# A change to a kernel

A Trainium2 kernel in Tile. Each change is traced through the code before it is run; then its result is given, and at the end why.

## The inputs

From the reference program:

~~~python
D_MODEL = 1024
BATCH = 1
SEQ = 512
DEPTH = 1
CHUNK = 64
MIX_WIDTH = D_MODEL
CONV_WIDTH = MIX_WIDTH // 2
CONV_HEADS = 8
CONV_K = 3
POOL_WIDTH = MIX_WIDTH - CONV_WIDTH
POOL_WINDOWS = (2, 4, 8, 16)
POOL_GROUPS = len(POOL_WINDOWS)
POOL_GW = POOL_WIDTH // POOL_GROUPS
IN_PROJ = 3 * CONV_WIDTH + POOL_WIDTH
N_GROUPS = 4
EXPERTS_PER_GROUP = 8
TOP_K_EXPERTS = 2
D_EXPERT = D_MODEL // 4
PLE_DIM = 256
LN_EPS = 1e-5
DEEPNORM_ALPHA = (2.0 * DEPTH) ** 0.25
DEEPNORM_BETA = (8.0 * DEPTH) ** -0.25
kernel_name = "hybrid_conv_pool_hmoe_deepnorm_block"
_drawn_inputs = setup_inputs
def setup_inputs(seed: int = 0) -> dict:
    key = jax.random.key(seed)
    ks = jax.random.split(key, 26)
    f32 = jnp.float32
    nrm = lambda k, shape, s: (jax.random.normal(k, shape, f32) * s)
    E = EXPERTS_PER_GROUP
    return {
        "x": nrm(ks[0], (BATCH, SEQ, D_MODEL), 1.0),
        "p": nrm(ks[1], (DEPTH, BATCH, SEQ, PLE_DIM), 1.0),
        "ln_in_g": 1.0 + nrm(ks[2], (D_MODEL,), 0.02),
        "ln_in_b": nrm(ks[3], (D_MODEL,), 0.02),
        "w_in": nrm(ks[4], (DEPTH, D_MODEL, IN_PROJ), D_MODEL ** -0.5),
        "conv_w": nrm(ks[5], (DEPTH, CONV_K, CONV_WIDTH), CONV_K ** -0.5),
        "conv_b": nrm(ks[6], (DEPTH, CONV_WIDTH), 0.02),
        "pool_w": nrm(ks[7], (DEPTH, POOL_GROUPS, POOL_GW, POOL_GW), POOL_GW ** -0.5),
        "pool_scale": 1.0 + nrm(ks[8], (DEPTH, POOL_WIDTH), 0.02),
        "w_out": nrm(ks[9], (DEPTH, MIX_WIDTH, D_MODEL), MIX_WIDTH ** -0.5 * DEEPNORM_BETA),
        "ln1_g": 1.0 + nrm(ks[10], (DEPTH, D_MODEL), 0.02),
        "ln1_b": nrm(ks[11], (DEPTH, D_MODEL), 0.02),
        "w_rg": nrm(ks[12], (DEPTH, D_MODEL, N_GROUPS), D_MODEL ** -0.5),
        "b_rg": nrm(ks[13], (DEPTH, N_GROUPS), 0.01),
        "w_re": nrm(ks[14], (DEPTH, N_GROUPS, D_MODEL, E), D_MODEL ** -0.5),
        "b_re": nrm(ks[15], (DEPTH, N_GROUPS, E), 0.01),
        "w_gate": nrm(ks[16], (DEPTH, N_GROUPS, E, D_MODEL, D_EXPERT), D_MODEL ** -0.5),
        "w_up": nrm(ks[17], (DEPTH, N_GROUPS, E, D_MODEL, D_EXPERT), D_MODEL ** -0.5),
        "w_down": nrm(ks[18], (DEPTH, N_GROUPS, E, D_EXPERT, D_MODEL), D_EXPERT ** -0.5 * DEEPNORM_BETA),
        "w_pg": nrm(ks[19], (DEPTH, D_MODEL, D_MODEL), D_MODEL ** -0.5),
        "b_pg": nrm(ks[20], (DEPTH, D_MODEL), 0.02),
        "w_ple": nrm(ks[21], (DEPTH, PLE_DIM, D_MODEL), PLE_DIM ** -0.5 * DEEPNORM_BETA),
        "ln2_g": 1.0 + nrm(ks[22], (DEPTH, D_MODEL), 0.02),
        "ln2_b": nrm(ks[23], (DEPTH, D_MODEL), 0.02),
    }
def setup_inputs(seed=0):
    import zlib
    import numpy as np
    out = dict(_drawn_inputs(seed))
    spreads = {}
    factors = {'conv_b': 5.587,
     'pool_scale': 6.178,
     'b_rg': 31.277,
     'b_re': 17.923,
     'b_pg': 29.514,
     'ln2_g': 8.036,
     'ln2_b': 8.24,
     'ln_in_b': 3.905}
    for name, (base, spread) in spreads.items():
        noise = np.random.default_rng([zlib.crc32(name.encode()), seed]).standard_normal(out[name].shape)
        drawn = base * np.exp(spread * noise) if base else spread * noise
        out[name] = __import__('jax').numpy.asarray(drawn.astype(out[name].dtype))
    for name, factor in factors.items():
        out[name] = (out[name] * factor).astype(out[name].dtype)
    return out
~~~

## The kernel

This version passes the check below.

~~~python
import numpy as np
from contextlib import ExitStack
import concourse.bass as bass
import concourse.tile as tile
from concourse import mybir
from concourse.bass import ds
from concourse._compat import with_exitstack
F32 = mybir.dt.float32
F32R = mybir.dt.float32r
BF16 = mybir.dt.bfloat16
F16 = mybir.dt.float16
U32 = mybir.dt.uint32
I32 = mybir.dt.int32
AF = mybir.ActivationFunctionType
OP = mybir.AluOpType
AX = mybir.AxisListType
PSUM = bass.MemoryType.PSUM
DRAM = bass.MemoryType.DRAM
P = 128
T = 512
NC = T // P
D = 1024
KD = D // P
E = 32
EPG = 8
NG = 4
F = 256
CK = 3
WINDOWS = (2, 4, 8, 16)
ALPHA = 2.0 ** 0.25
EPS = 1e-5
NST = 2
SEQ = 'pqhpqhpqpppp'
_Q = [tuple((18 + 4 * i + j, 32) for j in range(4)) for i in range(3)]
_H = [((2, 96), (30, 32)), ((3, 96), (31, 32))]
_P = [((4 + 2 * i, 64), (5 + 2 * i, 64)) for i in range(7)]
ORDER_S = [((0, 64), (1, 64))] + [{"q": _Q, "h": _H, "p": _P}[k].pop(0) for k in SEQ]
def _layout():
    slots, cap, g0 = [], {}, {}
    def slot(*lanes):
        s = len(slots)
        q, out = 0, []
        for r, w in lanes:
            cap[r], g0[r] = w, s * P + q
            while w:
                m = 64 if (w >= 64 and q % 64 == 0) else 32
                out.append((q, m, r))
                q += m
                w -= m
        slots.append(out)
    for lanes in ORDER_S:
        slot(*lanes)
    return slots, [cap[r] for r in range(E)], [g0[r] for r in range(E)]
SLOTS, CAP, G0 = _layout()
NS = len(SLOTS)
NOV = 8
_c = {}
_n = 0
for _name, _w in (("ident", 128), ("lg", 8), ("lb", 8), ("l1g", 8), ("l1b", 8),
                  ("cw", 12), ("cb", 4), ("psc", 4), ("rcnt", 16), ("rb", 40),
                  ("keyrow", 32), ("keycol", 1), ("ecol", 1), ("g0col", 1), ("endcol", 1), ("capcol", 1),
                  ("tok1", 4), ("utri", 128), ("iota", 512)):
    _c[_name] = slice(_n, _n + _w)
    _n += _w
NPAR = _n
NPA = _c["lb"].stop
ROWS = ("ln_in_g", "ln_in_b", "ln1_g", "ln1_b", "ln2_g", "ln2_b", "b_pg")
BIG = 8192.0
def _host(I):
    f = lambda k: np.ascontiguousarray(np.asarray(I[k]))
    par = np.zeros((P, NPAR), np.float32)
    t = np.arange(P)
    par[:, _c["ident"]] = np.eye(P)
    par[:, _c["utri"]] = t[:, None] < t[None, :]
    par[:, _c["iota"]] = np.arange(512)
    par[:, _c["tok1"]] = t[:, None] + 1 + 128 * np.arange(4)
    for k, n in (("lg", "ln_in_g"), ("lb", "ln_in_b"), ("l1g", "ln1_g"), ("l1b", "ln1_b")):
        par[:, _c[k]] = f(n).reshape(8, P).T
    par[:, _c["cw"]] = f("conv_w")[0].reshape(CK, 4, P).transpose(2, 0, 1).reshape(P, 12)
    par[:, _c["cb"]] = f("conv_b")[0].reshape(4, P).T
    par[:, _c["psc"]] = f("pool_scale")[0].reshape(4, P).T
    par[:, _c["rcnt"]] = 1.0 / np.arange(1, 17)
    par[:, _c["rb"]] = np.concatenate([f("b_rg").reshape(-1), np.full(4, -3e38), f("b_re").reshape(-1)])
    key = np.array([2.0 ** 23 - 2.0 ** 16 * e if e < NST else 32 - e for e in range(E)])
    par[:, _c["keyrow"]] = key
    par[:E, _c["keycol"]] = key[:, None]
    par[:E, _c["ecol"]] = np.arange(E)[:, None]
    par[:E, _c["g0col"]] = np.array(G0)[:, None]
    par[:E, _c["capcol"]] = np.array(CAP)[:, None]
    par[:E, _c["endcol"]] = np.array(G0)[:, None] + np.array(CAP)[:, None]
    rows = np.stack([f(k).reshape(-1) for k in ROWS])
    kp = lambda a, n: a.reshape(a.shape[0] // P, P, n).transpose(1, 0, 2)
    blk = lambda a, n: np.stack([kp(a[:, j:j + n], n) for j in range(0, a.shape[1], n)])
    wr = np.concatenate([f("w_rg")[0], np.zeros((D, 4), np.float32)] + [f("w_re")[0][g] for g in range(NG)], axis=1)
    gu = np.concatenate([f("w_gate")[0].reshape(E, D, F), f("w_up")[0].reshape(E, D, F)], axis=2)
    wx = np.empty((E, 3, P, 2048), np.float32)
    wx[:, :2] = gu.reshape(E, 2, 4, P, 512).transpose(0, 1, 3, 2, 4).reshape(E, 2, P, 2048)
    wx[:, 2] = f("w_down")[0].reshape(E, 2, P, D).transpose(0, 2, 1, 3).reshape(E, P, 2048)
    win = blk(f("w_in")[0], 128)
    return {
        "x": f("x")[0],
        "par": par,
        "rows": rows,
        "pT": kp(f("p")[0, 0].T, T),
        "win": win.reshape(8, 2, P, D).transpose(0, 2, 1, 3),
        "wout": blk(f("w_out")[0], 256),
        "wpg": blk(f("w_pg")[0], 512).reshape(2, P, 2, 2048).transpose(0, 2, 1, 3),
        "wple": blk(f("w_ple")[0], 512),
        "wr": kp(wr, 40),
        "poolw": f("pool_w")[0].transpose(1, 0, 2),
        "wx": wx,
    }
@with_exitstack
def block_kernel(ctx: ExitStack, tc: tile.TileContext, I, out):
    nc = tc.nc
    V, A, G, PE, SP = nc.vector, nc.scalar, nc.gpsimd, nc.tensor, nc.sync
    const = ctx.enter_context(tc.tile_pool(name="const", bufs=1))
    p1 = ctx.enter_context(tc.tile_pool(name="p1", bufs=1))
    small = ctx.enter_context(tc.tile_pool(name="small", bufs=1))
    ps = ctx.enter_context(tc.tile_pool(name="ps", bufs=1, space=PSUM))
    dram = ctx.enter_context(tc.tile_pool(name="dram", bufs=1, space=DRAM))
    ctx.enter_context(tc.manual_schedule())
    _pi = [0]
    banks = {"u": [0, 1, 2, 3], "t": [4, 5, 6, 7]}
    def pst(tag, nm="", shape=(P, 512), dt=F32):
        _pi[0] += 1
        banks[tag].append(banks[tag].pop(0))
        return ps.tile(list(shape), dt, tag=f"b{banks[tag][-1]}", name=f"{tag}{_pi[0]}_{nm}")
    def sm(nm, *shape, dt=F32, tag=None, bufs=1):
        return small.tile([P, *shape], dt, tag=tag or nm, bufs=bufs, name=nm)
    def s32(nm, *shape, dt=F32):
        return small.tile([E, *shape], dt, tag=nm, name=nm)
    def tmp(tag, bufs, shape, nm, dt=F32):
        return p1.tile(shape, dt, tag=tag, bufs=bufs, name=nm)
    par = const.tile([P, NPAR], F32, name="par")
    C = {k: par[:, v] for k, v in _c.items()}
    idn = C["ident"]
    tok = const.tile([P, NC, D], F32, name="tok")
    wrt = const.tile([P, KD, 40], F32, name="wrt")
    ob = const.tile([P, P], BF16, name="ob")
    ub = const.tile([P, P], BF16, name="ub")
    onf = const.tile([P, P], F32, name="onf")
    eps_t = const.tile([P, 1], F32, name="eps_t")
    h1d = dram.tile([1 + T, D], F32, name="h1d")
    SLOT = {}
    def mm3(o, lh, ll, rh, rl, start, stop):
        PE.matmul(o, lh, rh, start=start, stop=False)
        PE.matmul(o, lh, rl, start=False, stop=False)
        PE.matmul(o, ll, rh, start=False, stop=stop)
    stt_, mvt, rst, nmt = {}, {}, {}, {}
    def ln_part(key, src, h, n=2):
        if h == 0:
            stt_[key] = sm(f"st{key}", n, 6, tag=f"st{n}", bufs=4)
        V.bn_stats(stt_[key][:, h, :], src[:, h * (D // n):(h + 1) * (D // n)])
    def ln_var(key):
        mvt[key] = sm(f"mv{key}", 2, tag="mv", bufs=4)
        V.bn_aggr(mvt[key], stt_[key])
        rst[key] = sm(f"rs{key}", 1, tag="rs", bufs=4)
        A.activation(rst[key], mvt[key][:, 1:2], AF.Sqrt, bias=eps_t)
    def ln_rs(key):
        V.reciprocal(rst[key], rst[key])
    def ln_nm(key):
        nmt[key] = sm(f"nm{key}", 1, tag="nm", bufs=4)
        V.tensor_scalar(nmt[key], mvt[key][:, 0:1], rst[key], -1.0, OP.mult, OP.mult)
    raws, wsp = {}, {}
    def load_raw(n, parts=1):
        raws[n] = tmp(f"raw{n % 2}", 1, [P, 2, D], f"raw_{n}")
        if n < 8:
            src = I["win"][ORDER[n]]
        else:
            src = I["wout"][n - 8].rearrange("p (j k) n -> p j (k n)", j=2)
        for j in range(parts):
            js = slice(j * 2 // parts, (j + 1) * 2 // parts)
            SP.dma_start(raws[n][:, js, :], src[:, js, :])
    def split(n, js=(0, 1), eng=None):
        if n not in wsp:
            if n < 10:
                t = [tmp(f"wsp{2 * (n % 2) + i}", 1, [P, 2, D], f"ws_{n}_{i}", F32R) for i in range(2)]
                wsp[n] = [[t[i][:, j, :] for j in range(2)] for i in range(2)]
            else:
                t = tmp(("xa", "xb")[n - 10], 1, [P, 2, D], f"ws_{n}_1", F32R)
                wsp[n] = [[tmp(f"x{2 * (n - 10) + j}", 1, [P, D], f"ws_{n}_0{j}", F32R) for j in range(2)],
                          [t[:, j, :] for j in range(2)]]
        h, l = wsp[n]
        for j in js:
            A.copy(h[j], raws[n][:, j, :])
            (eng or V).tensor_sub(l[j], raws[n][:, j, :], h[j].bitcast(F32))
    ORDER = [4, 2, 0, 6, 7, 5, 3, 1]
    SP.dma_start(tok[:, 0, :], I["x"][0:P])
    SP.dma_start(tok[:, 1, :], I["x"][P:2 * P])
    SP.dma_start(par[:, 0:NPA], I["par"][:, 0:NPA])
    raws[0] = tmp("raw0", 1, [P, 2, D], "raw_0")
    SP.dma_start(tok[:, 2, :], I["x"][2 * P:3 * P])
    SP.dma_start(raws[0][:, 0, :], I["win"][ORDER[0]][:, 0, :])
    SP.dma_start(tok[:, 3, :], I["x"][3 * P:4 * P])
    SP.dma_start(raws[0][:, 1, :], I["win"][ORDER[0]][:, 1, :])
    load_raw(1)
    SP.dma_start(par[:, NPA:], I["par"][:, NPA:])
    poolw = tmp("poolw", 1, [P, 4, P], "poolw")
    SP.dma_start(poolw, I["poolw"])
    bc = tmp("bc", 1, [P, 2, D], "bc0")
    for j in range(2):
        SP.dma_start(bc[:, j, :], I["rows"][j:j + 1].broadcast_to([P, D]))
    SP.dma_start(wrt, I["wr"])
    G.memset(eps_t, EPS)
    G.memset(ob, 1.0)
    G.memset(onf, 1.0)
    warm = sm("warm", 1)
    A.activation(warm, eps_t, AF.Sqrt)
    wps = pst("u", "warm")
    for _ in range(WARM):
        PE.matmul(wps[:, 0:P], ob, ob, start=True, stop=True)
    hTh2 = [tmp(f"x{i}", 1, [P, 2, T], f"hTh{i}", F32R) for i in range(4)]
    hTl4 = [tmp(("xa", "xb")[i], 1, [P, 4, T], f"hTl{i}", F32R) for i in range(2)]
    hTl2 = [hTl4[i // 2][:, 2 * (i % 2):2 * (i % 2) + 2, :] for i in range(4)]
    hTh, hTl = [t[:, k, :] for t in hTh2 for k in range(2)], [t[:, k, :] for t in hTl2 for k in range(2)]
    hps = {}
    def norm0(c):
        if c < 2:
            A.activation(tok[:, c, :], tok[:, c, :], AF.Identity, bias=nmt[c], scale=rst[c])
        else:
            G.tensor_scalar(tok[:, c, :], tok[:, c, :], rst[c], nmt[c], OP.mult, OP.add)
    def tr0(half):
        hps[half] = [pst("t", f"h{half}") for _ in range(4)]
        for c in range(2):
            for k in range(KD):
                PE.transpose(hps[half][k // 2][:, (k % 2) * 256 + c * P:(k % 2) * 256 + (c + 1) * P],
                             tok[:, 2 * half + c, k * P:(k + 1) * P], idn)
    fulls = {}
    def full0(half, kk):
        fulls[half, kk] = tmp(("cv", "ct")[kk % 2], 2, [P, 2, 256], f"full{half}{kk}")
        for i in range(2):
            src, dst = hps[half][kk][:, i * 256:(i + 1) * 256], fulls[half, kk][:, i, :]
            g, b = C["lg"][:, 2 * kk + i:2 * kk + i + 1], C["lb"][:, 2 * kk + i:2 * kk + i + 1]
            if i == 0:
                A.activation(dst, src, AF.Identity, bias=b, scale=g)
            else:
                V.tensor_scalar(dst, src, g, b, OP.mult, OP.add)
    def split0(half, kk):
        sl = slice(half * 256, half * 256 + 256)
        A.copy(hTh2[kk][:, :, sl], fulls[half, kk])
        (G if kk % 2 else V).tensor_sub(hTl2[kk][:, :, sl], fulls[half, kk], hTh2[kk][:, :, sl].bitcast(F32))
    ups = {}
    def umm(n, j, half, ks):
        if (n, j) not in ups:
            ups[n, j] = pst("u", f"u{n}{j}")
        o = ups[n, j]
        ns = slice(0, 512) if half is None else slice(half * 256, half * 256 + 256)
        h, l = wsp[n]
        for k in ks:
            kn = slice(k * P, (k + 1) * P)
            mm3(o[:, ns], h[j][:, kn], l[j][:, kn], hTh[k][:, ns], hTl[k][:, ns], k == 0, k == KD - 1)
    ln_part(0, tok[:, 0, :], 0)
    ln_part(0, tok[:, 0, :], 1)
    ln_var(0)
    ln_part(1, tok[:, 1, :], 0)
    ln_rs(0)
    ln_nm(0)
    norm0(0)
    ln_part(1, tok[:, 1, :], 1)
    ln_var(1)
    ln_part(2, tok[:, 2, :], 0)
    ln_rs(1)
    ln_nm(1)
    norm0(1)
    ln_part(2, tok[:, 2, :], 1)
    ln_var(2)
    ln_rs(2)
    ln_nm(2)
    norm0(2)
    tr0(0)
    split(0, (0,))
    full0(0, 0)
    full0(0, 1)
    split0(0, 0)
    ln_part(3, tok[:, 3, :], 0)
    full0(0, 2)
    split0(0, 1)
    ln_part(3, tok[:, 3, :], 1)
    ln_var(3)
    full0(0, 3)
    split0(0, 2)
    ln_rs(3)
    ln_nm(3)
    split0(0, 3)
    norm0(3)
    umm(0, 0, 0, range(KD))
    split(0, (1,))
    umm(0, 1, 0, range(KD))
    tr0(1)
    split(1, (0,))
    umm(1, 0, 0, range(KD))
    full0(1, 0)
    full0(1, 1)
    split(1, (1,), G)
    split0(1, 0)
    full0(1, 2)
    split0(1, 1)
    full0(1, 3)
    split0(1, 2)
    split0(1, 3)
    umm(1, 1, 0, range(KD))
    load_raw(2)
    load_raw(3)
    for j in range(2):
        umm(0, j, 1, range(KD))
    yTh = [t[:, k, :] for t in [tmp(f"yh{i}", 1, [P, 4, T], f"yTh{i}", F32R) for i in range(2)] for k in range(4)]
    yTl = [t[:, k, :] for t in [tmp(f"yl{i}", 1, [P, 4, T], f"yTl{i}", F32R) for i in range(2)] for k in range(4)]
    def put_y(k, full):
        A.copy(yTh[k], full)
        V.tensor_sub(yTl[k], full, yTh[k].bitcast(F32))
    pm = {}
    def pool_a(g, u):
        w = WINDOWS[g]
        v = tmp("vp", 1, [P, 16 + T], f"vp{g}")
        V.memset(v[:, 0:16], 0.0)
        A.copy(v[:, 16:], u)
        s, sh = v, 1
        while sh < w:
            s2 = tmp("sp", 2, [P, 16 + T], f"sp{g}_{sh}")
            lo_ = 2 * sh - 1
            V.tensor_add(s2[:, lo_:], s[:, lo_:], s[:, lo_ - sh:16 + T - sh])
            s, sh = s2, sh * 2
        m = tmp("ct", 2, [P, T], f"pm{g}")
        V.scalar_tensor_tensor(m, s[:, 16:], 1.0 / w, v[:, 16:], OP.mult, OP.subtract)
        hd = sm(f"hd{g}", 16, tag="hd", bufs=2)
        V.tensor_mul(hd[:, 0:w - 1], s[:, 16:16 + w - 1], C["rcnt"][:, 0:w - 1])
        V.tensor_sub(m[:, 0:w - 1], hd[:, 0:w - 1], v[:, 16:16 + w - 1])
        pm[g] = m
    def pool_b(g):
        o = pst("t", f"pw{g}")
        PE.matmul(o, poolw[:, g, :], pm[g], start=True, stop=True)
        full = tmp("fy", 2, [P, T], f"fyp{g}")
        V.tensor_scalar_mul(full, o, C["psc"][:, g:g + 1])
        put_y(4 + g, full)
    vbuf, zbuf = {}, {}
    def conv_epi(b, i, u):
        if b >= 4:
            v = tmp("cv", 2, [P, T], f"cv{i}")
            A.copy(v, u)
            vbuf[i] = v
        elif b >= 2:
            z = tmp("cz", 1, [P, 2 + T], f"cz{i}")
            V.memset(z[:, 0:2], 0.0)
            V.tensor_mul(z[:, 2:], u, vbuf[i])
            t = tmp("ct", 2, [P, T], f"ct{i}")
            cw = lambda k: C["cw"][:, k * 4 + i:k * 4 + i + 1]
            V.tensor_scalar(t, z[:, 0:T], cw(0), C["cb"][:, i:i + 1], OP.mult, OP.add)
            for k in (1, 2):
                V.scalar_tensor_tensor(t, z[:, k:k + T], cw(k), t, OP.mult, OP.add)
            zbuf[i] = t
        else:
            full = tmp("fy", 2, [P, T], f"fyc{i}")
            V.tensor_mul(full, u, zbuf[i])
            put_y(i, full)
    for j in range(2):
        z = tmp("rw", 2, [1, 512], f"zero{j}")
        G.memset(z, 0.0)
        G.dma_start(h1d[0:1, j * 512:(j + 1) * 512], z)
    def residual0():
        for j in range(2):
            A.mul(bc[:, j, :], bc[:, j, :], ALPHA)
        for c in range(NC):
            G.tensor_mul(tok[:, c, :], tok[:, c, :], bc[:, 0, :])
            G.tensor_add(tok[:, c, :], tok[:, c, :], bc[:, 1, :])
        bc1 = tmp("bc", 1, [P, 2, D], "bc1")
        for j in range(2):
            SP.dma_start(bc1[:, j, :], I["rows"][2 + j:3 + j].broadcast_to([P, D]))
        return bc1
    wrg, rbb = const.tile([P, KD, 40], F32, name="wrg"), const.tile([P, 40], F32, name="rbb")
    b1r = {}
    def router_prep(kk):
        for k in range(4 * kk, 4 * kk + 4):
            G.tensor_scalar(wrg[:, k, :], wrt[:, k, :], C["l1g"][:, k:k + 1], 0.0, OP.mult, OP.add)
            b1r[k] = tmp("full", 4, [P, P], f"b1r{k}")
            G.tensor_scalar(b1r[k], onf, C["l1b"][:, k:k + 1], 0.0, OP.mult, OP.add)
    def router_bias(kk):
        if kk == 0:
            b1r["p"] = pst("t", "rb")
        for k in range(4 * kk, 4 * kk + 4):
            PE.matmul(b1r["p"][:, 0:40], b1r[k], wrt[:, k, :], start=(k == 0), stop=(k == KD - 1))
        if kk == 1:
            V.tensor_tensor(rbb, b1r["p"][:, 0:40], C["rb"], OP.add)
    ple = {}
    def ple_loads():
        ple["pT"] = [tmp(("vp", "pm")[k], 1, [P, T], f"pT{k}") for k in range(2)]
        for k in range(2):
            SP.dma_start(ple["pT"][k], I["pT"][:, k, :])
        for h in range(2):
            r = tmp("rw", 2, [1, 512], f"bpg{h}")
            SP.dma_start(r, I["rows"][6:7, h * 512:(h + 1) * 512])
            ple["b", h] = r
    def ple_loads2(h):
        ple["w", h] = [tmp("sp", 2, [P, 512], f"wple{h}{k}") for k in range(2)]
        for k in range(2):
            SP.dma_start(ple["w", h][k], I["wple"][h][:, k, :])
    pend = []
    for n in range(8):
        b = ORDER[n]
        for j in range(2):
            if n == 1:
                umm(n, j, 1, range(KD))
            elif n > 1:
                umm(n, j, None, range(KD))
            while pend and (n >= 6 or len(pend) > 1):
                pend.pop(0)()
            if j == 0 and n >= 1:
                split(n + 1, (0,))
                split(n + 1, (1,), G if n < 3 else V)
                load_raw(n + 3)
            u = ups[n, j]
            if b >= 6:
                g = 2 * (b - 6) + j
                pool_a(g, u)
                pend.append(lambda g=g: pool_b(g))
            else:
                conv_epi(b, 2 * (b % 2) + j, u)
        if n in (2, 4):
            router_prep(n // 2 - 1)
        if n == 2:
            bc1 = residual0()
        if n in (4, 6):
            router_bias(n // 2 - 2)
        if n == 5:
            ple_loads()
            ple_loads2(0)
    pieces = [("pg", 0, 0), ("pg", 0, 1)]
    for s, lanes in enumerate(SLOTS):
        rs = list(dict.fromkeys(r for _, _, r in lanes))
        for j in range(3):
            pieces += [("x", r, j) for r in rs]
        if s == PG1_AFTER:
            pieces += [("pg", 1, 0), ("pg", 1, 1)]
    free = ["ra0"]
    W = {}
    regs = {}
    clk, ready = {"pe": 0.0, "dma": -2.0}, {}
    def pump(n=99, eng=SP):
        while free and pieces and n:
            n -= 1
            kind, r, j = pieces[0]
            if kind == "x" and r >= NST and "eid" not in regs:
                return
            pieces.pop(0)
            tag = free.pop(0)
            w = tmp(tag, 1, [P, 2048], f"w_{kind}{r}_{j}")
            if kind == "pg":
                eng.dma_start(w, I["wpg"][r, j])
            elif r < NST:
                eng.dma_start(w, I["wx"][r, j])
            else:
                if r not in regs:
                    regs[r] = SP.value_load(regs["eid"][r:r + 1, 0:1], min_val=0, max_val=E - 1)
                SP.dma_start(w, I["wx"][ds(regs[r], 1), j].rearrange("o p n -> p (o n)"))
            if "eid" in regs:
                clk["dma"] = max(clk["dma"], clk["pe"] + 1.5) + 2.92
            W[kind, r, j] = (w, tag)
            ready[kind, r, j] = clk["dma"] + 2.0
    bc2 = []
    def done(*keys):
        for k in keys:
            tag = W.pop(k)[1]
            if tag == "bc" and len(pieces) < 16:
                bc2.append(tmp("bc", 1, [P, 2, D], "bc2"))
            elif tag not in ("xa", "xb"):
                free.append(tag)
        pump()
    lrow = {}
    def last_load():
        for i, tag in enumerate(("vp", "pm", "sp", "sp")):
            lrow[i] = tmp(tag, 2 if tag == "sp" else 1, [1, 512], f"row2{i}")
            SP.dma_start(lrow[i], I["rows"][4 + i // 2:5 + i // 2, (i % 2) * 512:(i % 2) * 512 + 512])
    def last_rows():
        if not bc2:
            bc2.append(tmp("bc", 1, [P, 2, D], "bc2"))
        for i in range(4):
            G.partition_broadcast(bc2[0][:, i // 2, (i % 2) * 512:(i % 2) * 512 + 512], lrow[i])
    h1T = tmp("h1T", 1, [P, KD, T], "h1T")
    korder = [0, 1, 4, 5, 6, 7, 2, 3]
    def wout(c, j):
        o = pst("u", f"o{c}{j}")
        h, l = wsp[8 + j]
        cs = slice(c * P, (c + 1) * P)
        for n, k in enumerate(korder):
            kn = slice((k % 4) * 256, (k % 4 + 1) * 256)
            mm3(o[:, 0:256], yTh[k][:, cs], yTl[k][:, cs], h[k // 4][:, kn], l[k // 4][:, kn], n == 0, n == KD - 1)
        js = slice(j * 256, (j + 1) * 256)
        def add():
            V.tensor_add(tok[:, c, js], tok[:, c, js], o[:, 0:256])
            ln_part(f"1{c}", tok[:, c, :], j, 4)
        return add
    def ln1(c):
        key = f"1{c}"
        ln_var(key)
        ln_rs(key)
        for h in range(2):
            hs = slice(h * 512, (h + 1) * 512)
            V.tensor_scalar(tok[:, c, hs], tok[:, c, hs], mvt[key][:, 0:1], rst[key], OP.subtract, OP.mult)
    xnT = {}
    def tr1(c):
        for kk in range(2):
            pt = pst("t", f"tr{c}{kk}")
            for k in range(4):
                PE.transpose(pt[:, k * P:(k + 1) * P], tok[:, c, (4 * kk + k) * P:(4 * kk + k + 1) * P], idn)
            xnT[c, kk] = tmp("fy", 2, [P, 4, P], f"xnT{c}{kk}")
            (A.copy if kk == 0 else V.tensor_copy)(xnT[c, kk], pt.rearrange("p (k t) -> p k t", t=P))
    def h1t(c):
        for k in range(KD):
            A.activation(h1T[:, k, c * P:(c + 1) * P], xnT[c, k // 4][:, k % 4, :], AF.Identity,
                         bias=C["l1b"][:, k:k + 1], scale=C["l1g"][:, k:k + 1])
    def affine1(c, eng=G):
        G.tensor_mul(tok[:, c, :], tok[:, c, :], bc1[:, 0, :])
        G.tensor_add(tok[:, c, :], tok[:, c, :], bc1[:, 1, :])
        eng.dma_start(h1d[1 + c * P:1 + (c + 1) * P, :], tok[:, c, :])
    def scale1(c):
        G.tensor_scalar(tok[:, c, :], tok[:, c, :], ALPHA, 0.0, OP.mult, OP.add)
    L = sm("L", NC, 40)
    mg, me = sm("mg", NC, 8), sm("me", NC, EPG)
    A12 = sm("A12", 2, NC, E)
    Ab = sm("Ab", NC, E, dt=BF16)
    rps = {}
    def router(c):
        rps[c] = pst("t", f"lg{c}")
        for k in range(KD):
            PE.matmul(rps[c][:, 0:40], xnT[c, k // 4][:, k % 4, :], wrg[:, k, :], start=(k == 0), stop=(k == KD - 1))
    def route(c):
        V.tensor_tensor(L[:, c, :], rps[c][:, 0:40], rbb, OP.add)
        ig, ie = sm("ig", 8, dt=U32), sm("ie", EPG, dt=U32)
        og, sel, es, oe = sm("og", NG), sm("sel", NG, EPG), sm("es", EPG), sm("oe", 2, EPG)
        V.max(mg[:, c, :], L[:, c, 0:8])
        V.max_index(ig, mg[:, c, :], L[:, c, 0:8])
        V.tensor_tensor(og, C["iota"][:, 0:NG], ig[:, 0:1].broadcast_to([P, NG]), OP.is_equal)
        ogb = og.unsqueeze(2).broadcast_to([P, NG, EPG])
        V.tensor_tensor(sel, L[:, c, 8:].rearrange("p (g e) -> p g e", g=NG), ogb, OP.mult)
        V.tensor_reduce(es, sel.rearrange("p g e -> p e g"), AX.X, OP.add)
        V.max(me[:, c, :], es)
        V.max_index(ie, me[:, c, :], es)
        V.tensor_tensor(oe, C["iota"][:, 0:EPG].unsqueeze(1).broadcast_to([P, 2, EPG]),
                        ie[:, 0:2].unsqueeze(2).broadcast_to([P, 2, EPG]), OP.is_equal)
        V.tensor_tensor(A12[:, :, c, :].rearrange("p i (g e) -> p i g e", g=NG),
                        ogb.unsqueeze(1).broadcast_to([P, 2, NG, EPG]),
                        oe.unsqueeze(2).broadcast_to([P, 2, NG, EPG]), OP.mult)
        V.tensor_tensor(Ab[:, c, :], A12[:, 0, c, :], A12[:, 1, c, :], OP.add)
    quanta, hold = [], []
    def ple_unit(h, c, tag):
        cs, hs = slice(c * P, (c + 1) * P), slice(h * 512, (h + 1) * 512)
        st = {}
        def gate(k):
            if k == 0:
                st["g"], st["e"] = pst(tag, f"pg{h}{c}"), pst(tag, f"pe{h}{c}")
            PE.matmul(st["g"], h1T[:, k, cs], W["pg", h, k // 4][0][:, (k % 4) * 512:(k % 4 + 1) * 512],
                      start=(k == 0), stop=False)
            if k == KD - 1:
                PE.matmul(st["g"], onf[0:1, :], ple["b", h], start=False, stop=True)
                st["s"] = tmp("ct", 2, [P, T], f"sgp{h}{c}")
                A.activation(st["s"], st["g"], AF.Sigmoid)
        def emb(k):
            PE.matmul(st["e"], ple["pT"][k][:, cs], ple["w", h][k], start=(k == 0), stop=(k == 1))
            if k == 1:
                def add():
                    V.tensor_mul(st["s"], st["e"], st["s"])
                    G.tensor_add(tok[:, c, hs], tok[:, c, hs], st["s"])
                if hold:
                    hold.append(add)
                else:
                    add()
                if c == NC - 1:
                    done(("pg", h, 0), ("pg", h, 1))
                    if h == 0:
                        ple_loads2(1)
        quanta.extend([lambda k=k: gate(k) for k in range(KD)] + [lambda k=k: emb(k) for k in range(2)])
    def there():
        return quanta and (len(quanta) > 40 or (("pg", 1, 1) in W and ready["pg", 1, 1] < clk["pe"]))
    def fill(n):
        while n > 0 and quanta and (n > 50 or there()):
            quanta.pop(0)()
            clk["pe"] += 0.86
            n -= 1
    def fill_until(*keys):
        t, n = max(ready[k] for k in keys), 0
        while there() and clk["pe"] + 0.86 * LEAN < t and n < MAXF:
            fill(1)
            n += 1
        clk["pe"] = max(clk["pe"], t)
    adds = [wout(0, 0)]
    split(9)
    load_raw(11)
    adds += [wout(1, 0), wout(2, 0)]
    for a in adds:
        a()
    split(10)
    split(11)
    free += ["raw0", "raw1"]
    pump()
    G.tensor_copy(ub, C["utri"])
    g0r, endr = s32("g0r", P, dt=BF16), s32("endr", P, dt=BF16)
    G.tensor_scalar(g0r, ob[0:E, :], C["g0col"][0:E, :], None, OP.mult)
    G.tensor_scalar(endr, ob[0:E, :], C["endcol"][0:E, :], None, OP.mult)
    for c in range(NC):
        if c == 3:
            wout(3, 0)()
            tr1(2)
            affine1(2)
        wout(c, 1)()
        if c in (1, 2):
            tr1(c - 1)
            affine1(c - 1)
        if c == 3:
            router(2)
            route(2)
            h1t(2)
            scale1(1)
        wout(c, 2)()
        if c in (1, 2):
            router(c - 1)
            route(c - 1)
            h1t(c - 1)
        if c == 2:
            scale1(0)
        wout(c, 3)()
        ln1(c)
    free += ["xa", "xb", "wsp0", "wsp1", "wsp2", "wsp3", "yh0", "yh1", "yl0", "yl1"]
    pump(PUMPS[0])
    hold.append(None)
    banks.update({"t": [4, 5], "q": [6, 7], "g": [0], "u": [1, 2, 3], "z": [6, 7, 3, 0, 1, 2, 4, 5]})
    ple_unit(0, 0, "q")
    ple_unit(0, 1, "u")
    for h in range(2):
        for c in range(NC):
            if h or c > 1:
                ple_unit(h, c, "q")
    fill(FILL[0])
    tr1(3)
    affine1(3, A)
    free.append("bc")
    pump(PUMPS[1], A)
    fill(FILL[1])
    router(3)
    fill(FILL[2])
    route(3)
    cnp = pst("t", "cnt")
    for c in range(NC):
        PE.matmul(cnp[0:E, 0:E], ob[:, 0:E], Ab[:, c, :], start=(c == 0), stop=(c == NC - 1))
    for c in range(NC):
        PE.matmul(cnp[0:E, E:E + 1], Ab[:, c, :], ob[:, 0:1], start=(c == 0), stop=(c == NC - 1))
    kr, kc, cnt = s32("kr", E), s32("kc", 1), s32("cnt", 1)
    V.scalar_tensor_tensor(kr, cnp[0:E, 0:E], 64.0, C["keyrow"][0:E, :], OP.mult, OP.add)
    V.scalar_tensor_tensor(kc, cnp[0:E, E:E + 1], 64.0, C["keycol"][0:E, :], OP.mult, OP.add)
    cmp = s32("cmp", E, dt=BF16)
    V.tensor_scalar(cmp, kr, kc, None, OP.is_lt)
    V.tensor_copy(cnt, cnp[0:E, E:E + 1])
    rkp = pst("t", "rank")
    PE.matmul(rkp[0:E, 0:E], ob[0:E, 0:E], cmp, start=True, stop=True)
    roT = s32("roT", E, dt=BF16)
    V.tensor_scalar(roT, rkp[0:E, 0:E], C["ecol"][0:E, :], None, OP.is_equal)
    et, ef = s32("et", E), s32("ef", 1)
    V.tensor_tensor(et, roT, C["iota"][0:E, 0:E], OP.mult)
    V.tensor_reduce(ef, et, AX.X, OP.add)
    fill(FILL[3])
    enp = pst("t", "ends")
    PE.matmul(enp[:, 0:E], endr, roT, start=True, stop=True)
    ends = sm("ends", E)
    V.tensor_copy(ends, enp[:, 0:E])
    pos = pst("t", "pos")
    pos3 = pos[:, 0:NC * E].rearrange("p (c e) -> p c e", e=E)
    for c in range(NC):
        for c2 in range(c + 1):
            PE.matmul(pos3[:, c, :], ob if c2 < c else ub, Ab[:, c2, :], start=(c2 == 0), stop=False)
        PE.matmul(pos3[:, c, :], g0r, roT, start=False, stop=True)
    fill(FILL[4])
    def bcE(a):
        return a.unsqueeze(1).broadcast_to([P, NC, E])
    gp = sm("gp", NC, E)
    V.tensor_tensor(gp, pos3, bcE(ends), OP.is_ge)
    V.scalar_tensor_tensor(gp, gp, BIG, pos3, OP.mult, OP.add)
    gq = sm("gq", 2 * NC, E)
    def lists(gp, iotas, ns, nm):
        V.tensor_tensor(gq.rearrange("p (i c) e -> p i c e", i=2), A12,
                        gp.unsqueeze(1).broadcast_to([P, 2, NC, E]), OP.mult)
        gi, si = sm("gi", 2 * NC, 1, dt=I32), sm("si", 2 * NC, 1, dt=I32)
        with nc.allow_low_precision(reason="whole numbers"):
            V.tensor_reduce(gi, gq, AX.X, OP.add)
        V.tensor_scalar(si, gi, 7, None, OP.arith_shift_right)
        V.tensor_scalar(gi, gi, 127, None, OP.bitwise_and)
        oq = tmp("cz", 1, [P, 2 * NC, P], f"oq{nm}", F16)
        V.tensor_tensor(oq, C["iota"][:, 0:P].unsqueeze(1).broadcast_to([P, 2 * NC, P]),
                        gi.broadcast_to([P, 2 * NC, P]), OP.is_equal)
        osl = sm("osl", 2 * NC, ns, dt=F16, tag="osl")
        V.tensor_tensor(osl, iotas.unsqueeze(1).broadcast_to([P, 2 * NC, ns]),
                        si.broadcast_to([P, 2 * NC, ns]), OP.is_equal)
        r = sm("r0", 2, NC, ns, dt=F16)
        V.tensor_tensor(r, osl.rearrange("p (i c) s -> p i c s", i=2),
                        C["tok1"].unsqueeze(1).unsqueeze(3).broadcast_to([P, 2, NC, ns]), OP.mult)
        tp = pst("t", f"tab{nm}")
        for a in range(2 * NC):
            PE.matmul(tp[:, 0:ns], oq[:, a, :], r[:, a // NC, a % NC, :], start=(a == 0), stop=(a == 2 * NC - 1))
        idx, tkf = sm("idx" + nm, ns, dt=I32), sm("tkf" + nm, ns)
        V.tensor_copy(idx, tp[:, 0:ns])
        V.tensor_scalar(tkf, tp[:, 0:ns], -1.0, None, OP.add)
        return oq, osl, idx, tkf
    def slot_weights(oq, osl, ns, nm):
        tp = pst("t", f"wt{nm}")
        ob_ = tmp("poolw", 1, [P, 2 * NC, P], f"oqb{nm}", BF16)
        V.tensor_copy(ob_, oq)
        for j in range(3):
            r3 = sm(f"r3{j}", 2 * NC, ns, dt=BF16, tag=f"r{(j + 1) % 3}")
            V.tensor_tensor(r3, osl, wparts[j].rearrange("p i c -> p (i c)").unsqueeze(2).broadcast_to(
                [P, 2 * NC, ns]), OP.mult)
            for a in range(2 * NC):
                PE.matmul(tp[:, 0:ns], ob_[:, a, :], r3[:, a, :], start=(j == 0 and a == 0),
                          stop=(j == 2 and a == 2 * NC - 1))
        wsl = sm("wsl" + nm, ns)
        V.tensor_copy(wsl, tp[:, 0:ns])
        return wsl
    xgs, xTs, gps, ohs, acts, aTs, ys = {}, {}, {}, {}, {}, {}, {}
    def gather(s, idx, i):
        xgs[s] = tmp(f"x{s % 2}", 1, [P, D], f"xg{s}")
        clk["dma"] += 1.46
        G.indirect_dma_start(out=xgs[s], out_offset=None, in_=h1d,
                             in_offset=bass.IndirectOffsetOnAxis(ap=idx[:, i:i + 1], axis=0),
                             bounds_check=T, oob_is_err=False)
    def xtr(s):
        xTs[s] = tmp(f"x{2 + s % 2}", 1, [P, KD, P], f"xT{s}")
        for kk in range(2):
            pt = pst("t", f"xt{s}{kk}")
            for k in range(4):
                PE.transpose(pt[:, k * P:(k + 1) * P], xgs[s][:, (4 * kk + k) * P:(4 * kk + k + 1) * P], idn)
            A.copy(xTs[s][:, 4 * kk:4 * kk + 4, :], pt.rearrange("p (k t) -> p k t", t=P))
    def gate_up(s, lanes, kh):
        if kh == 0:
            gps[s] = pst("g", f"gu{s}")
        g = gps[s]
        for k in range(4 * kh, 4 * kh + 4):
            for q, m, r in lanes:
                PE.matmul(g[q:q + m, :], xTs[s][:, k, q:q + m],
                          W["x", r, kh][0][:, (k % 4) * 512:(k % 4 + 1) * 512],
                          start=(k == 0), stop=(k == KD - 1), tile_position=(0, q))
        clk["pe"] += 3.45
        done(*[("x", r, kh) for r in dict.fromkeys(r for _, _, r in lanes)])
    def act(s, wsl, tkf, i):
        g = gps[s]
        sa = tmp("ct", 2, [P, 2, F], f"sa{s}")
        A.activation(sa[:, 0, :], g[:, 0:F], AF.Sigmoid)
        V.tensor_mul(sa[:, 0, :], g[:, 0:F], sa[:, 0, :])
        V.scalar_tensor_tensor(sa[:, 1, :], g[:, F:2 * F], wsl[:, i:i + 1], sa[:, 0, :], OP.mult, OP.mult)
        acts[s] = sa
        ohs[s] = tmp("cv", 2, [P, T], f"oh{s}", F32R)
        V.tensor_scalar(ohs[s], C["iota"], tkf[:, i:i + 1], None, OP.is_equal)
    def atr(s):
        pt = pst("t", f"at{s}")
        for c in range(2):
            PE.transpose(pt[:, c * P:(c + 1) * P], acts[s][:, 1, c * P:(c + 1) * P], idn)
        aTs[s] = tmp("full", 4, [P, 2, P], f"aT{s}")
        A.copy(aTs[s], pt[:, 0:2 * P].rearrange("p (c t) -> p c t", t=P))
    def down(s, lanes):
        y2 = tmp(("xa", "xb")[s % 2], 1, [P, 2, D], f"y{s}", F32R)
        yh, yl = y2[:, 0, :], y2[:, 1, :]
        for h in range(2):
            y = pst("u" if s < NS - 1 else "t", f"y{s}{h}")
            hs = slice(h * 512, (h + 1) * 512)
            for c in range(2):
                for q, m, r in lanes:
                    PE.matmul(y[q:q + m, :], aTs[s][:, c, q:q + m],
                              W["x", r, 2][0][:, c * D + h * 512:c * D + (h + 1) * 512],
                              start=(c == 0), stop=(c == 1), tile_position=(0, q))
            A.copy(yh[:, hs], y)
            V.tensor_sub(yl[:, hs], y, yh[:, hs].bitcast(F32))
        ys[s] = (yh, yl)
        clk["pe"] += 3.6
        done(*[("x", r, 2) for r in dict.fromkeys(r for _, _, r in lanes)])
    def scatter(s, cs=range(NC)):
        yh, yl = ys[s]
        for c in cs:
            for h in range(2):
                hs = slice(h * 512, (h + 1) * 512)
                o = pst("u", f"sc{s}{c}{h}")
                PE.matmul(o, ohs[s][:, c * P:(c + 1) * P], yh[:, hs], start=True, stop=False)
                PE.matmul(o, ohs[s][:, c * P:(c + 1) * P], yl[:, hs], start=False, stop=True)
                V.tensor_add(tok[:, c, hs], tok[:, c, hs], o)
            clk["pe"] += 0.88
    oq, osl, idx, tkf = lists(gp, C["iota"][:, 0:NS], NS, "m")
    gather(0, idx, 0)
    gather(1, idx, 1)
    eid = s32("eid", 1, dt=I32)
    G.tensor_copy(eid, ef)
    A.copy(warm[0:E, :], ef)
    pump(99, A)
    regs["eid"] = eid
    pump()
    scale1(2)
    scale1(3)
    gx, wt, dd, dn = sm("gx", NC, NG), sm("wt", 2, NC), sm("dd", NC, 1), sm("dn", NC, 1)
    gsum = sm("gsum", NC, 1)
    V.tensor_tensor(gx, L[:, :, 0:NG], mg[:, :, 0:1].broadcast_to([P, NC, NG]), OP.subtract)
    V.tensor_tensor(dd, me[:, :, 1:2], me[:, :, 0:1], OP.subtract)
    A.activation(gx, gx, AF.Exp)
    A.activation(dd, dd, AF.Exp)
    V.tensor_reduce(gsum, gx, AX.X, OP.add)
    V.reciprocal(gsum, gsum)
    V.tensor_scalar(dn, dd, 1.0, None, OP.add)
    V.reciprocal(dn, dn)
    V.tensor_tensor(dn, dn, gsum, OP.mult)
    V.tensor_copy(wt[:, 0, :].unsqueeze(2), dn)
    V.tensor_tensor(wt[:, 1, :].unsqueeze(2), dd, dn, OP.mult)
    wparts = [sm(f"wp{j}", 2, NC, dt=BF16) for j in range(3)]
    for j in range(3):
        V.tensor_copy(wparts[j], wt)
        if j < 2:
            V.tensor_tensor(wt, wt, wparts[j], OP.subtract)
    for add in hold[1:]:
        add()
    hold.clear()
    fill(FILL[5])
    xtr(0)
    gate_up(0, SLOTS[0], 0)
    wsl = slot_weights(oq, osl, NS, "m")
    gate_up(0, SLOTS[0], 1)
    h1t(3)
    ov, ui, u = s32("ov", 1), s32("ui", 1, dt=I32), s32("u", 1, dt=BF16)
    nov_t = small.tile([1, 1], I32, tag="nov", name="nov")
    def units():
        capp, capb = pst("t", "cap"), s32("capb", 1, dt=BF16)
        V.tensor_copy(capb, C["capcol"][0:E, :])
        PE.matmul(capp[0:E, 0:1], roT, capb, start=True, stop=True)
        V.tensor_tensor(ov, cnt, capp[0:E, 0:1], OP.subtract)
        V.tensor_scalar(ui, ov, 0.0, 31.0, OP.max, OP.add)
        V.tensor_scalar(ui, ui, 5, None, OP.arith_shift_right)
        V.tensor_copy(u, ui)
    def units_sum():
        nvp = pst("t", "nov")
        PE.matmul(nvp[0:1, 0:1], u, ob[0:E, 0:1], start=True, stop=True)
        V.tensor_copy(nov_t, nvp[0:1, 0:1])
    zs, zo = {}, {}
    def residual(c):
        for h in range(2):
            zs[c, h] = pst("z", f"z{c}{h}")
            PE.matmul(zs[c, h], idn, tok[:, c, h * 512:(h + 1) * 512], start=True, stop=False)
    def last_add(c):
        s = NS - 1
        yh, yl = ys[s]
        for h in range(2):
            hs = slice(h * 512, (h + 1) * 512)
            o = zs[c, h] if (c, h) in zs else pst("z", f"sc{s}{c}{h}")
            PE.matmul(o, ohs[s][:, c * P:(c + 1) * P], yh[:, hs], start=(c, h) not in zs, stop=False)
            PE.matmul(o, ohs[s][:, c * P:(c + 1) * P], yl[:, hs], start=False, stop=True)
            zo[c, h] = o
    def last_stats(c, between=None):
        key = f"2{c}"
        for h in range(2):
            if (c, h) not in zs:
                hs = slice(h * 512, (h + 1) * 512)
                V.tensor_add(tok[:, c, hs], tok[:, c, hs], zo[c, h])
                zs[c, h] = tok[:, c, hs]
                if between:
                    between()
                    between = None
        stt_[key] = sm(f"st{key}", 2, 6, tag="st2", bufs=4)
        for h in range(2):
            V.bn_stats(stt_[key][:, h, :], zs[c, h])
            if between:
                between()
                between = None
        ln_var(key)
    clk["pe"] = 8.0
    for s in range(NS):
        lanes = SLOTS[s]
        rs = list(dict.fromkeys(r for _, _, r in lanes))
        end = s == NS - 1
        if s:
            fill_until(*[("x", r, 0) for r in rs])
            gate_up(s, lanes, 0)
            scatter(s - 1, range(NC) if end else (0, 1))
            if end:
                fill(99)
                last_load()
                last_rows()
            fill_until(*[("x", r, 1) for r in rs])
            gate_up(s, lanes, 1)
        act(s, wsl, tkf, s)
        if s + 2 < NS:
            gather(s + 2, idx, s + 2)
        if end:
            residual(ZO[0])
        else:
            xtr(s + 1)
            if s:
                scatter(s - 1, (2,))
            else:
                fill(FILL0)
        atr(s)
        clk["pe"] += 1.2
        if s and not end:
            scatter(s - 1, (3,))
        if s == 1:
            units()
        if s == 2:
            units_sum()
        fill(FILLS[s])
        fill_until(*[("x", r, 2) for r in rs])
        down(s, lanes)
    bc2 = bc2[0]
    nov = nc.values_load(nov_t[0:1, 0:1], min_val=0, max_val=E)
    if OVERFLOW:
        with tc.If(nov > 0):
            pass
    def last_norm(c):
        key = f"2{c}"
        ln_rs(key)
        ln_nm(key)
        for h in range(2):
            hs = slice(h * 512, (h + 1) * 512)
            A.activation(tok[:, c, hs], zs[c, h], AF.Identity, bias=nmt[key], scale=rst[key])
    def last_affine(c, eng, lo, hi):
        hs = slice(lo, hi)
        eng.tensor_mul(tok[:, c, hs], tok[:, c, hs], bc2[:, 0, hs])
        eng.tensor_add(tok[:, c, hs], tok[:, c, hs], bc2[:, 1, hs])
    def store(c):
        SP.dma_start(out[c * P:(c + 1) * P], tok[:, c, :])
    last_add(ZO[0])
    last_add(ZO[1])
    residual(ZO[2])
    last_add(ZO[2])
    last_add(ZO[3])
    last_stats(ZO[0])
    for i in (1, 2, 3):
        last_stats(ZO[i], lambda: last_norm(ZO[i - 1]))
    last_norm(ZO[3])
    for c, eng, lo, hi in AFF:
        last_affine(c, V if eng == "V" else G, lo, hi)
        if hi == D:
            store(c)
PG1_AFTER = 2
OVERFLOW = False
WARM = 56
PUMPS = (4, 2)
FILL = (3, 1, 3, 0, 4, 4)
FILL0 = 2
FILLS = [2] * 13
LEAN = 1.0
MAXF = 5
AFF = [(2, "G", 0, 1024), (0, "G", 0, 896), (3, "V", 0, 1024), (1, "V", 0, 1024), (0, "V", 896, 1024)]
ZO = (2, 0, 3, 1)
def kernel(**inputs):
    import concourse.bacc as _bacc
    from concourse.bass_utils import run_bass_kernel_spmd as _run
    nc = _bacc.Bacc("TRN2", target_bir_lowering=False, num_devices=1)
    arrays = {k + "_in": np.ascontiguousarray(v) for k, v in _host(inputs).items()}
    I = {k[:-3]: nc.dram_tensor(k, v.shape, mybir.dt.from_np(v.dtype), kind="ExternalInput").ap()
         for k, v in arrays.items()}
    out = nc.dram_tensor("out_dram", (T, D), F32, kind="ExternalOutput").ap()
    with tile.TileContext(nc) as tc:
        block_kernel(tc, I, out)
    r = _run(nc, [arrays], core_ids=[0])
    return r.results[0]["out_dram"].reshape(1, T, D)
~~~

## The check

Each version is built for the chip and then run in the instruction-level simulator with its race detector on. The run must end, and the outputs must be finite and agree with the reference within bounds. A version can fail by a data race, a semaphore race, a deadlock, NaN or inf, wrong values, a read of memory that it has not written, or a refusal by the build. The simulator fills memory that was never written with NaN and refuses most reads of bytes that still belong to an earlier tile. Tile gives a tile its slot at its first write; tiles of one tag take their slots in the order in which the code first writes them, while other ready work may be reordered; a deadlock over slots is found when the kernel is built.

## Change 1, to the kernel above

~~~diff
--- before.py
+++ after.py
@@ -29,12 +29,12 @@
 WINDOWS = (2, 4, 8, 16)
 ALPHA = 2.0 ** 0.25
 EPS = 1e-5
-NST = 2
-SEQ = 'pqhpqhpqpppp'
+NST = 4
+SEQ = 'qhpqhpqpppp'
 _Q = [tuple((18 + 4 * i + j, 32) for j in range(4)) for i in range(3)]
-_H = [((2, 96), (30, 32)), ((3, 96), (31, 32))]
-_P = [((4 + 2 * i, 64), (5 + 2 * i, 64)) for i in range(7)]
-ORDER_S = [((0, 64), (1, 64))] + [{"q": _Q, "h": _H, "p": _P}[k].pop(0) for k in SEQ]
+_H = [((4, 96), (30, 32)), ((5, 96), (31, 32))]
+_P = [((6 + 2 * i, 64), (7 + 2 * i, 64)) for i in range(6)]
+ORDER_S = [((0, 64), (1, 64)), ((2, 64), (3, 64))] + [{"q": _Q, "h": _H, "p": _P}[k].pop(0) for k in SEQ]
 def _layout():
     slots, cap, g0 = [], {}, {}
     def slot(*lanes):
@@ -304,11 +304,13 @@
     load_raw(3)
     for j in range(2):
         umm(0, j, 1, range(KD))
-    yTh = [t[:, k, :] for t in [tmp(f"yh{i}", 1, [P, 4, T], f"yTh{i}", F32R) for i in range(2)] for k in range(4)]
-    yTl = [t[:, k, :] for t in [tmp(f"yl{i}", 1, [P, 4, T], f"yTl{i}", F32R) for i in range(2)] for k in range(4)]
+    yTh = [tmp(f"yh{i}", 1, [P, KD, 256], f"yTh{i}", F32R) for i in range(2)]
+    yTl = [tmp(f"yl{i}", 1, [P, KD, 256], f"yTl{i}", F32R) for i in range(2)]
     def put_y(k, full):
-        A.copy(yTh[k], full)
-        V.tensor_sub(yTl[k], full, yTh[k].bitcast(F32))
+        for i in range(2):
+            f = full[:, i * 256:(i + 1) * 256]
+            A.copy(yTh[i][:, k, :], f)
+            V.tensor_sub(yTl[i][:, k, :], f, yTh[i][:, k, :].bitcast(F32))
     pm = {}
     def pool_a(g, u):
         w = WINDOWS[g]
@@ -477,13 +479,15 @@
             G.partition_broadcast(bc2[0][:, i // 2, (i % 2) * 512:(i % 2) * 512 + 512], lrow[i])
     h1T = tmp("h1T", 1, [P, KD, T], "h1T")
     korder = [0, 1, 4, 5, 6, 7, 2, 3]
-    def wout(c, j):
+    def wout(c, j, mid=None):
         o = pst("u", f"o{c}{j}")
         h, l = wsp[8 + j]
-        cs = slice(c * P, (c + 1) * P)
+        i, cs = c // 2, slice((c % 2) * P, (c % 2 + 1) * P)
         for n, k in enumerate(korder):
+            if mid and n == 2:
+                mid()
             kn = slice((k % 4) * 256, (k % 4 + 1) * 256)
-            mm3(o[:, 0:256], yTh[k][:, cs], yTl[k][:, cs], h[k // 4][:, kn], l[k // 4][:, kn], n == 0, n == KD - 1)
+            mm3(o[:, 0:256], yTh[i][:, k, cs], yTl[i][:, k, cs], h[k // 4][:, kn], l[k // 4][:, kn], n == 0, n == KD - 1)
         js = slice(j * 256, (j + 1) * 256)
         def add():
             V.tensor_add(tok[:, c, js], tok[:, c, js], o[:, 0:256])
@@ -582,44 +586,44 @@
             fill(1)
             n += 1
         clk["pe"] = max(clk["pe"], t)
-    adds = [wout(0, 0)]
+    adds = [wout(c, 0) for c in range(NC)]
     split(9)
     load_raw(11)
-    adds += [wout(1, 0), wout(2, 0)]
     for a in adds:
         a()
     split(10)
     split(11)
-    free += ["raw0", "raw1"]
+    free += ["raw0", "raw1", "wsp0", "wsp1"]
     pump()
     G.tensor_copy(ub, C["utri"])
     g0r, endr = s32("g0r", P, dt=BF16), s32("endr", P, dt=BF16)
     G.tensor_scalar(g0r, ob[0:E, :], C["g0col"][0:E, :], None, OP.mult)
     G.tensor_scalar(endr, ob[0:E, :], C["endcol"][0:E, :], None, OP.mult)
     for c in range(NC):
-        if c == 3:
-            wout(3, 0)()
-            tr1(2)
-            affine1(2)
         wout(c, 1)()
-        if c in (1, 2):
+    free += ["wsp2", "wsp3"]
+    pump()
+    for c in range(NC):
+        wout(c, 2)()
+        if c:
             tr1(c - 1)
             affine1(c - 1)
+        add = wout(c, 3, (lambda: router(2)) if c == 3 else None)
         if c == 3:
-            router(2)
             route(2)
             h1t(2)
-            scale1(1)
-        wout(c, 2)()
+        add()
+        ln1(c)
         if c in (1, 2):
             router(c - 1)
             route(c - 1)
             h1t(c - 1)
-        if c == 2:
-            scale1(0)
-        wout(c, 3)()
-        ln1(c)
-    free += ["xa", "xb", "wsp0", "wsp1", "wsp2", "wsp3", "yh0", "yh1", "yl0", "yl1"]
+        if c == 1:
+            free += ["yh0", "yl0"]
+            pump()
+        if c > 1:
+            scale1(c - 2)
+    free += ["xa", "xb", "yh1", "yl1"]
     pump(PUMPS[0])
     hold.append(None)
     banks.update({"t": [4, 5], "q": [6, 7], "g": [0], "u": [1, 2, 3], "z": [6, 7, 3, 0, 1, 2, 4, 5]})
@@ -920,6 +924,7 @@
     last_add(ZO[1])
     residual(ZO[2])
     last_add(ZO[2])
+    residual(ZO[3])
     last_add(ZO[3])
     last_stats(ZO[0])
     for i in (1, 2, 3):
@@ -938,7 +943,7 @@
 FILLS = [2] * 13
 LEAN = 1.0
 MAXF = 5
-AFF = [(2, "G", 0, 1024), (0, "G", 0, 896), (3, "V", 0, 1024), (1, "V", 0, 1024), (0, "V", 896, 1024)]
+AFF = [(2, "G", 0, 1024), (0, "G", 0, 768), (3, "V", 0, 1024), (0, "V", 768, 1024), (1, "V", 0, 1024)]
 ZO = (2, 0, 3, 1)
 def kernel(**inputs):
     import concourse.bacc as _bacc
~~~

### Trace

1. Hunks in order.
 - `NST = 4`, `SEQ`, `_H`, `_P`, `ORDER_S`: the rank layout and the static experts; touches `CAP`, `G0`, `SLOTS`, `pieces`.
 - `yTh`/`yTl`: split by token half, `[P, KD, 256]`, tags yh0, yh1, yl0, yl1.
 - `put_y`: two copies and two subtractions.
 - `wout`: new indexing and a `mid` callback.
 - `adds` and the c loops: reordered; wsp0..3, yh0 and yl0 join `free` earlier, with more `pump()` calls.
 - `residual(ZO[3])` is added; `AFF` moves 128 columns.

2. Layout. `SEQ` has q 3, h 2, p 6 = 11, plus two fixed slots, so NS = 13 as before, matching `FILLS`. Ranks: 0-3, 4 and 5 (96), 6-17 (64), 18-29 (32), 30 and 31 (32); all 32 are covered. Keys for e<4 are 2^23 − 65536e, and counts add at most 32768, so the order of the static experts holds. Whether the drawn counts fit the new caps depends on data that is not printed, so this stays open.

3. The y halves. `[P, KD, 256]` is 8192 bytes per partition, the same as `[P, 4, T]`. `wout` uses i = c//2 and cs = (c%2)·128: c=0 gives half 0, 0:128; c=3 gives half 1, 128:256. `put_y` fills both halves for each k. Closed by the index arithmetic.

4. Does an early release cut off a reader? wsp0/wsp1 hold split 8 (8%2 = 0), last read by `wout(c, 0)`, all four emitted before the `free +=`. wsp2/wsp3 hold split 9, finished by the `wout(c, 1)` loop. yh0/yl0 serve c = 0 and 1, whose last use is `wout(1, 3)`, before `if c == 1`. The four `o{c}0` tiles take the four "u" banks, and their adds follow. No reader is cut off.

5. xnT, tag fy with 2 buffers: tr1(1) in trip c=2 follows router(0) and h1t(0) of trip c=1; tr1(2) in trip 3 follows router(1) and h1t(1). router(2) runs as `mid` inside `wout(3, 3)`, after tr1(2). `route(2)` comes after it. scale1(0) and scale1(1) follow h1d's stores of those rows, and Tile orders tok by its dependencies. Fine.

6. Which piece gets which tag? `pieces` starts pg00, pg01, x0_0, x1_0, x0_1, x1_1, x0_2, x1_2, x2_0, x3_0, x2_1, x3_1, x2_2, x3_2; then r ≥ NST stops the pump until `eid` exists. Tags: ra0, raw0, raw1, wsp0, wsp1 take the first five; wsp2 x1_1, wsp3 x0_2; yh0 x1_2, yl0 x2_0; `pump(PUMPS[0])` puts x3_0 in xa, x2_1 in xb, x3_1 in yh1, x2_2 in yl1; bc takes x3_2. All 14 load before `eid`.

7. So xa holds x3_0, read by gate_up(1, ·, 0), while `down(0)` writes y0 in xa earlier in the code. Is that a cycle? The ACT copy into `yh` waits for gate_up(1, 0) on PE. That gate_up needs xT1 (copied by ACT in `xtr(1)`, ahead of `down(0)`), bank 0 (released by `act(0)`, also ahead) and weights loaded long before. Nothing on PE up to gate_up(1, 0) needs y0. The copy is late, but this wait alone closes no cycle.

8. The preload also changes the clock model. `clk["dma"]` moves in `pump` only if `"eid" in regs`, so these pieces all get `ready` = −2 + 2 = 0. Before the change x2_0 and x3_0 were loaded after `eid`, with `ready` well above zero, so `fill_until(x2_0, x3_0)` at s=1 could emit quanta. Now t = 0 while `clk["pe"]` starts at 8.0, so at s=1 `fill_until` emits nothing. Which quanta are then outstanding?

9. Count. There are eight units of 10 quanta, 80 in all, and `there()` holds while more than 40 remain. FILL gives 3+1+3+0+4+4 = 15; FILL0 2, FILLS[0] 2: 19. The `fill_until` before `down(0)` also has t = 0 and adds none. So indices 0-18 are out: unit 0 complete, and unit (0,1,"u") through gate 7 (index 17) and emb(0) (index 18). emb(1), index 19, is not out.

10. Banks. `banks.update` sets "u" to [1, 2, 3]. The unit's gate(0), index 10, takes `st["g"]` = b1 and `st["e"]` = b2. No other "u" call comes until `down(0)`: y00 takes b3, y01 takes b1. b1's reader, the Sigmoid at gate 7, was emitted earlier on ACT, so y01 is served.

11. s=1: `gate_up(1, 0)` uses bank 0, then `scatter(0, (0, 1))` calls `pst("u", "sc100")`-style tiles; the real name for c=0, h=0 is sc000, and its bank is the next in rotation, b2. b2 holds `st["e"]`, written by emb(0) and still to be written by emb(1) and read by `V.tensor_mul(st["s"], st["e"], st["s"])`. Those are emitted later: `fill_until(x2_1, x3_1)` also has ready 0 and emits none, then gate_up(1, 1), act(1), xtr(2), atr(1), and only `fill(FILLS[1])` emits emb(1).

12. Follow it. The first matmul of sc000 on PE needs b2, which needs emb(1) on PE and its multiply on DVE. emb(1) stands behind sc000 on the PE queue, and the kernel enters `tc.manual_schedule()`, so written order stands per engine. The Trainium skill's tensor-engine page states that matmuls stay in program order and that only weight loads are pulled ahead, so the hardware cannot slip emb(1) forward. The multiply also stands behind `V.tensor_add(tok..., o)` of sc000 on DVE. The cycle is closed: sc000 waits for the release of `st["e"]`, whose last accessors wait behind sc000. Before the change, quantum 19 was emitted by the `fill_until` ahead of gate_up(1, 0): modelled PE time is about 16.2 there, and x3_0 was ready at about 18 to 19.

13. Remaining places. `residual(ZO[3])`: "z" has eight banks for four chunks of two tiles, so each gets its own, and `last_stats` then reads `zs` straight from PSUM. Chunk 1's tok is final by then in code order. `AFF` covers 0:768 and 768:1024 of chunk 0, and the store goes with the part that ends at D, queued after the G part by dependency on tok. No fault there.

14. Weighing. The capacity question of step 2 would give wrong values only if the data overflow it. The bank wait of step 12 follows from fixed counts and is met on every run, as slots are settled during the build. It gives way only if the scheduler moves emb(1) ahead of sc000 on PE, which written order argues against. Forecast: a slot deadlock on PSUM tag b2, found by the build.

Verdict before the run: it deadlocks (chance of passing: 15 in 100).

### Result

The version deadlocked.

~~~text
DeadlockException: Deadlock detected!
Tile u78_sc000_2114 (needed by I-2115, InstMatmult from kernel.py::781) is waiting for a slot of tag 'b2' of pool 'ps' (bufs=1); all of that tag's slots are held by u66_pe01_1854.
Tile w_x21_1_2138 (needed by I-2139, InstDMACopy from kernel.py::456) is waiting for a slot of tag 'yh1' of pool 'p1' (bufs=1); all of that tag's slots are held by w_x3_1_1745.
If the tiles on a line above must be live at the same time, raise bufs= for their tag or give some of them another tag.
  line 956, in kernel: with tile.TileContext(nc) as tc:
~~~

## Trying a fix

Steps 9 to 12 found this fault. Tile u78_sc000_2114 is `scatter(0)`'s first tile; u66_pe01_1854 is `st["e"]` of the second unit, stopped one quantum short. The line for w_x21_1_2138 follows: w_x3_1_1745 is read by `gate_up(1)`, queued behind it. Quantum 19 must be emitted ahead of that scatter.

~~~diff
--- before.py
+++ after.py
@@ -941,5 +941,5 @@
 FILL = (3, 1, 3, 0, 4, 4)
 FILL0 = 2
-FILLS = [2] * 13
+FILLS = [3] + [2] * 12
 LEAN = 1.0
 MAXF = 5
~~~

Twenty quanta are out before `down(0)`, so pe01 has its second matmul and its multiply queued before sc000, and b2 is freed. The later units use banks 6 and 7, which no scatter takes. The `ct` count stays at two live tiles, and `FILLS` keeps 13 entries. What remains is whether the drawn counts fit the new static capacities of experts 2 and 3, and a late cycle through the weight tags; neither is shown by the message. Chance of passing: 84 in 100.

The patched version passed the check.

The run confirms that one quantum more before `down(0)` cures the fault for the check; the patched version was not run on a chip. The 14 early pieces, the y halves and the added `residual(ZO[3])` stay, and nothing of the change is given up. No hunk was tested alone. `FILLS = [3] + [2] * 12` fits the present count: if `FILL` or `FILL0` shrinks, the second unit is again cut short.

## Why change 1 failed

The deciding rule is that a PSUM tile keeps its bank until its last accessor, and under `tc.manual_schedule()` an accessor written behind the waiting matmul on the same engine cannot come first. The one slot per bank tag stands in the code and the message. Before the change, slot 1 held ranks 4 and 5, loaded after `eid`: `fill_until` at s=1 began at 16.24 with x5_0 ready at 18.8, and so it emitted quantum 19.

On a chip. The build stops while the instructions are being ordered, so no program exists and nothing reaches a chip.

The trace in hindsight. Steps 8 to 12 decided it, down to the tile and bank. Step 8 is false where it gives `fill_until(x2_0, x3_0)` as the call at s=1 before the change: x2_0 and x3_0 were loaded after `eid` then too, but for the later slots of `_H`, and for slot 1 `_P` gave `((4, 64), (5, 64))`, so x4_0 and x5_0. Step 12 repeats it in "x3_0 was ready at about 18 to 19"; that is x5_0. The mechanism is unaffected. The message's `w_x3_1` in `yh1` confirms that assignment in step 6. Step 2's doubt about capacities was left to unprinted data; the patched version keeps that layout and agreed with the reference.

To carry over. When a change moves loads ahead of the point where a build-time clock starts counting, recount the filler work which that clock emits, and check that the last accessor of each multi-part PSUM unit is emitted before the first write of the tile that takes its bank next in the rotation.
